# A change to a kernel

A Trainium2 kernel in Tile for eight cores. Each change is traced through the code before it is run; then its result is given, and at the end why.

## The inputs

From the reference program:

~~~python
D_MODEL = 1024
BATCH = 1
SEQ = 1024
DEPTH = 1
CHUNK = 64
NORM_EPS = 1e-6
NEG_INF = -1e30
SWA_HEADS = 8
SWA_KV_HEADS = 2
SWA_HEAD_DIM = 64
SWA_WINDOW = 128
SWA_WINDOW_CHUNKS = SWA_WINDOW // CHUNK
DIFF_HEADS = 4
DIFF_HEAD_DIM = 64
DIFF_Q_BLOCK = 128
A_Q = SWA_HEADS * SWA_HEAD_DIM
A_KV = SWA_KV_HEADS * SWA_HEAD_DIM
B_QK = DIFF_HEADS * 2 * DIFF_HEAD_DIM
B_V = DIFF_HEADS * 2 * DIFF_HEAD_DIM
N_BRANCHES = 2
GATE_W = N_BRANCHES * D_MODEL
SPLIT_WIDTHS = (A_Q, A_KV, A_KV, B_QK, B_QK, B_V, GATE_W)
IN_WIDTH = sum(SPLIT_WIDTHS)
PEER_HEADS = 8
PEER_N_KEYS = 128
PEER_EXPERTS = PEER_N_KEYS * PEER_N_KEYS
PEER_QUERY_DIM = 256
PEER_HALF = PEER_QUERY_DIM // 2
PEER_TOPK = 16
PEER_TOKEN_BLOCK = 128
kernel_name = "hybrid_swa_sink_diffattn_peer_block"
_drawn_inputs = setup_float32
def setup_float32(seed: int = 0) -> dict:
    key = jax.random.key(0)
    ks = jax.random.split(key, 18)
    D = D_MODEL
    nrm = lambda k, shape, s: jax.random.normal(k, shape, jnp.float32) * s
    return {
        "x": nrm(ks[0], (BATCH, SEQ, D), 1.0),
        "norm_mix_g": 1.0 + nrm(ks[1], (DEPTH, D), 0.02),
        "w_in": nrm(ks[2], (DEPTH, D, IN_WIDTH), D ** -0.5),
        "gate_bias": nrm(ks[3], (DEPTH, GATE_W), 0.1),
        "sinks": nrm(ks[4], (DEPTH, SWA_HEADS), 0.5),
        "diff_lambda": nrm(ks[5], (DEPTH, 4, DIFF_HEAD_DIM), 0.1),
        "diff_subln_g": 1.0 + nrm(ks[6], (DEPTH, 2 * DIFF_HEAD_DIM), 0.02),
        "w_up_a": nrm(ks[7], (DEPTH, A_Q, D), A_Q ** -0.5),
        "w_up_b": nrm(ks[8], (DEPTH, B_V, D), B_V ** -0.5),
        "w_out": nrm(ks[9], (DEPTH, D, D), D ** -0.5),
        "norm_ffn_g": 1.0 + nrm(ks[10], (DEPTH, D), 0.02),
        "peer_wq": nrm(ks[11], (DEPTH, D, PEER_HEADS * PEER_QUERY_DIM), D ** -0.5),
        "peer_subkeys": nrm(ks[12], (DEPTH, PEER_HEADS, 2, PEER_N_KEYS, PEER_HALF), PEER_HALF ** -0.5),
        "peer_u": nrm(ks[13], (DEPTH, PEER_EXPERTS, D), D ** -0.5),
        "peer_v": nrm(ks[14], (DEPTH, PEER_EXPERTS, D), PEER_HEADS ** -0.5),
        "norm_final_g": 1.0 + nrm(ks[15], (D,), 0.02),
    }
def setup_float32(seed=0):
    import zlib
    import numpy as np
    out = dict(_drawn_inputs(seed))
    spreads = {}
    factors = {'sinks': 6.239, 'diff_subln_g': 3.192, 'norm_final_g': 8.196, 'norm_ffn_g': 3.649}
    for name, (base, spread) in spreads.items():
        noise = np.random.default_rng([zlib.crc32(name.encode()), seed]).standard_normal(out[name].shape)
        drawn = base * np.exp(spread * noise) if base else spread * noise
        out[name] = __import__('jax').numpy.asarray(drawn.astype(out[name].dtype))
    for name, factor in factors.items():
        out[name] = (out[name] * factor).astype(out[name].dtype)
    return out
def setup_inputs():
    return {k: jnp.asarray(v).astype(jnp.bfloat16) for k, v in setup_float32(0).items()}
~~~

## The kernel

This version passes the check below. Parts that the changes do not touch are left out, as marked.

~~~python
# ... lines 1 to 3 stand in the diff
from concourse import mybir
BF = mybir.dt.bfloat16
F32 = mybir.dt.float32
I32 = mybir.dt.int32
ALU = mybir.AluOpType
ACTF = mybir.ActivationFunctionType
AX = mybir.AxisListType
GROUP = [list(range(8))]
EPS = 1e-6
# ... lines 13 to 23 left out
def _core_tables():
    ct = np.zeros((8, 128, 704), np.float32)
    aug = np.zeros((8, 33, 8, 4, 128), np.float32)
    q = np.arange(128)
    for c in range(8):
        s = 2.0 ** -(c + 1)
        k = np.arange(192) - 64
        b = -s * np.abs(q[:, None] - k[None, :])
# ... lines 32 to 48 left out
        aug[c, 2, :, 0, :] = (-d * 128.0 * np.arange(8))[:, None]
# ... lines 50 to 54 left out
    return ct.astype(ml_dtypes.bfloat16), aug.reshape(8, 33, 4096).astype(ml_dtypes.bfloat16)
SEGS = [(0, 0, 16), (1, 16, 8), (2, 24, 5), (3, 29, 4), (4, 33, 3)]
def _shared_tables():
    t = np.zeros((128, 128 + 240), np.float32)
    t[:, :128] = np.eye(128)
    p = np.arange(128)
    t[p, 128 + 112 + p % 16] = 1.0
    code = []
    for r1 in range(16):
        for r2 in range(16):
            if (r1 + 1) * (r2 + 1) <= 16:
                code.append(r1 * 16 + r2)
    assert len(code) == 50
    code = np.tile(np.array(code, np.int32), 8)
    return t.astype(ml_dtypes.bfloat16), np.broadcast_to(code, (128, 400)).copy()
def kernel(tc, ins, outs):
    nc = tc.nc
    ct_np, aug_np = _core_tables()
    sh_np, code_np = _shared_tables()
    ct_d = nc.inline_tensor(ct_np, name="core_tab")
# ... lines 75 to 80 stand in the diff
        tc.sbuf_pool(name="one", bufs=1) as one,
        tc.psum_pool(name="ps", bufs=8) as psp,
    ):
        def ps(name="ps"):
            return psp.tile([128, 512], F32, name=name, tag="ps")
        def psb(name="psb"):
            return psp.tile([128, 1024], BF, name=name, tag="ps")
        def send(cc, sem, out, in_, **kw):
            cc.remote_dma_broadcast_einops(out, in_, remote_sem=sem, **kw)
            cc.wait_inc(sem, 16, acquire=[out])
        def rsqrt(out, ss, scale, n, tag, p0=0, p1=128):
            v = one.tile([128, n], F32, name=tag + "_v")[p0:p1]
# ... lines 93 to 111 stand in the diff
            oR = fr.tile([128, 8, 192], BF, name="oR")
# ... lines 113 to 124 stand in the diff
                uv = ins["peer_u"][0].rearrange("(c p) d -> p c d", p=128)
                urs = {}
# ... lines 127 to 134 stand in the diff
                D.dma_start(out=ct[:], in_=ct_d[bass.ds(pid, 1), :, :].rearrange("a p n -> (a p) n"))
                sinkb = fr.tile([128, 1], BF, name="sinkb")
                D.dma_start(out=sinkb[:], in_=ins["sinks"][0:1, 0:1].to_broadcast([128, 1]))
                lamp = fr.tile([128, 256], BF, name="lamp")
                D.dma_start(out=lamp[:], in_=ins["diff_lambda"].rearrange("a b c -> a (b c)").to_broadcast([128, 256]))
                gsub = fr.tile([128, 1], BF, name="gsub")
                D.dma_start(out=gsub[:], in_=ins["diff_subln_g"].rearrange("a p -> p a"))
                gbias = fr.tile([128, 16], BF, name="gbias")
                D.dma_start(out=gbias[:], in_=ins["gate_bias"][0].rearrange("(c p) -> p c", p=128))
                wg = fr.tile([128, 8, 2048], BF, name="wg")
                wab = fr.tile([128, 8, 1024], BF, name="wab")
                wua, wub = wab[:, 0:4], wab[:, 4:8]
                wav = ins["w_up_a"][0].rearrange("(k p) n -> p k n", p=128)
                wbv = ins["w_up_b"][0].rearrange("(k p) n -> p k n", p=128)
                wov = ins["w_out"][0].rearrange("(k p) n -> p k n", p=128)
                later = []
                for i in range(8):
                    later.append(lambda i=i: D.dma_start(out=wg[:, :, 256 * i:256 * i + 256], in_=wq3[:, :, 2304 + 256 * i:2560 + 256 * i]))
                for k in range(2):
                    later.append(lambda k=k: D.dma_start(out=wua[:, 2 * k:2 * k + 2], in_=wav[:, 2 * k:2 * k + 2]))
# ... lines 155 to 176 stand in the diff
                        T.transpose(pt[:, k * 128:(k + 1) * 128], urs[i][:, k * 128:(k + 1) * 128], ident)
                    S.copy(uT[:, 0:4, i, :], pt[:, 0:512].rearrange("p (a b) -> p a b", a=4))
                    V.tensor_copy(out=uT[:, 4:8, i, :], in_=pt[:, 512:1024].rearrange("p (a b) -> p a b", a=4))
                    if later:
                        later.pop(0)()
                    if i + 4 < 16:
                        load_u(i + 4)
# ... lines 184 to 188 left out
                V.tensor_tensor(out=lprod[:], in0=lv[:, :, 0], in1=lv[:, :, 1], op=ALU.mult)
                lsum = fr.tile([128, 2], F32, name="lsum")
                V.tensor_reduce(out=lsum[:], in_=lprod[:], axis=AX.X, op=ALU.add)
                lexp = fr.tile([128, 2], F32, name="lexp")
                S.activation(lexp[:], lsum[:], ACTF.Exp)
                nlam = fr.tile([128, 1], F32, name="nlam")
                V.tensor_tensor(out=nlam[:], in0=lexp[:, 1:2], in1=lexp[:, 0:1], op=ALU.subtract)
                V.tensor_scalar(out=nlam[:], in0=nlam[:], scalar1=-0.2, scalar2=None, op0=ALU.add)
                gsub8 = fr.tile([128, 1], F32, name="gsub8")
                V.tensor_scalar(out=gsub8[:], in0=gsub[:], scalar1=0.8, scalar2=None, op0=ALU.mult)
                gbf = fr.tile([128, 16], F32, name="gbf")
# ... lines 200 to 207 stand in the diff
                        T.matmul(p[:], lhsT=wh[:, k, c0:c0 + 128], rhs=XN[:, k // 4, 4 * th:4 * th + 4, k % 4, :], start=(k == 0), stop=(k == 7))
                    pv = p[:].rearrange("p (a c) -> p a c", a=4)
                    S.activation(Tq[0:64, 4 * th:4 * th + 4, sq, :], pv[0:64], ACTF.Copy, scale=0.125)
                    V.tensor_copy(out=Tq[0:64, 4 * th:4 * th + 4, sk, :], in_=pv[64:128])
                def projv(r2):
                    p = ps()
                    for a in range(2):
                        for k in range(8):
                            T.matmul(p[:, a * 192:(a + 1) * 192], lhsT=XN[:, k // 4, 2 * r2 + a, k % 4, :], rhs=wh[:, k, 256:448], start=(k == 0), stop=(k == 7))
                    pv = p[:, 0:384].rearrange("p (a b) -> p a b", a=2)
                    V.tensor_copy(out=Vr[:, 2 * r2:2 * r2 + 2, 0:64], in_=pv[:, :, 0:64])
                    S.copy(Vr[:, 2 * r2:2 * r2 + 2, 65:193], pv[:, :, 64:192])
# ... lines 220 to 225 left out
                wo = fr.tile([128, 8, 1024], BF, name="wo", tag="XN")
                for k in range(4):
                    D.dma_start(out=wo[:, 2 * k:2 * k + 2], in_=wov[:, 2 * k:2 * k + 2])
                D.dma_start(out=wpq[:], in_=ins["peer_wq"][0].rearrange("(k p) n -> p k n", p=128))
                osrc = fr.tile([128, 8, 192], BF, name="osrc")
# ... lines 231 to 241 left out
                def swa_max(ii):
# ... lines 243 to 256 left out
                    sl = slice(2 * ii, 2 * ii + 2)
# ... lines 258 to 287 left out
                def diff_av(i):
# ... lines 289 to 294 left out
                    V.tensor_scalar(out=osrc[:, i, 64:192], in0=po[:, 0:128], scalar1=rc[:], scalar2=None, op0=ALU.mult)
                pws = {}
                def swa_exp(ii):
                    p = ps()
                    for h in range(2):
                        i = 2 * ii + h
                        o = h * 256
                        if i > 0:
                            T.matmul(p[:, o:o + 128], lhsT=Tq[0:97, i - 1, 3, :], rhs=Tq[0:97, i, 2, :], start=True, stop=False)
                            T.matmul(p[:, o:o + 128], lhsT=ident, rhs=ct[:, 320:448], start=False, stop=True)
                        T.matmul(p[:, o + 128:o + 256], lhsT=Tq[0:97, i, 3, :], rhs=Tq[0:97, i, 2, :], start=True, stop=False)
                        T.matmul(p[:, o + 128:o + 256], lhsT=ident, rhs=ct[:, 192:320], start=False, stop=True)
                    pw = pws[ii] = fr2.tile([128, 4, 128], BF, name="pw")
                    o = 1 if ii == 0 else 0
                    S.activation(pw[:, o:4].rearrange("p a b -> p (a b)"), p[:, o * 128:512], ACTF.Exp)
                def swa_av(ii):
                    pw = pws[ii]
                    po = ps()
                    for h in range(2):
                        i = 2 * ii + h
                        o = h * 65
                        if i > 0:
                            T.matmul(po[:, o:o + 65], lhsT=pw[:, 2 * h, :], rhs=Vr[:, i - 1, 0:65], start=True, stop=False)
                        T.matmul(po[:, o:o + 65], lhsT=pw[:, 2 * h + 1, :], rhs=Vr[:, i, 0:65], start=(i == 0), stop=True)
                    pov = po[:, 0:130].rearrange("p (a b) -> p a b", a=2)
                    den = fr2.tile([128, 2], F32, name="den")
# ... lines 321 to 364 stand in the diff
                rd = fr.tile([128, 4], F32, name="rd")
                rsqrt(rd[:], ssd[:], 1.0 / 128, 4, "nd")
                odn = fr.tile([128, 4, 128], BF, name="odn")
                V.tensor_tensor(out=odn[:], in0=od[:], in1=rd[:].unsqueeze(2).to_broadcast([128, 4, 128]), op=ALU.mult)
                oaT = fr.tile([128, 4, 128], BF, name="oaT")
                obT = fr.tile([128, 4, 128], BF, name="obT")
                pt = psb()
                for b in range(4):
                    T.transpose(pt[:, b * 128:(b + 1) * 128], oac[:, 2 * b:2 * b + 2, :].rearrange("p a b -> p (a b)"), ident)
                S.copy(oaT[:].rearrange("p a b -> p (a b)"), pt[:, 0:512])
                mT = fr.tile([128, 8, 128], BF, name="mT")
                def up(w, o, hf):
                    pp = ps()
                    for b in range(4):
                        c0 = (hf * 4 + b) * 128
                        for k in range(4):
                            T.matmul(pp[:, b * 128:(b + 1) * 128], lhsT=w[:, k, c0:c0 + 128], rhs=o[:, k, :], start=(k == 0), stop=(k == 3))
                    return pp
                pas = [up(wua, oaT, hf) for hf in range(2)]
                tas = []
                pt2 = psb()
                for b in range(4):
                    T.transpose(pt2[:, b * 128:(b + 1) * 128], odn[:, b, :], ident)
                V.tensor_scalar(out=obT[:].rearrange("p a b -> p (a b)"), in0=pt2[:, 0:512], scalar1=gsub8[:], scalar2=None, op0=ALU.mult)
                for hf in range(2):
                    ta = fr2.tile([128, 512], BF, name="ta")
                    V.scalar_tensor_tensor(out=ta[:], in0=gT[:, hf * 4:hf * 4 + 4, :].rearrange("p a b -> p (a b)"), scalar=1.0, in1=pas[hf][:], op0=ALU.add, op1=ALU.mult)
                    tas.append(ta)
                for hf in range(2):
                    pb2 = up(wub, obT, hf)
                    tb = fr2.tile([128, 512], BF, name="tb")
                    V.scalar_tensor_tensor(out=tb[:], in0=gT[:, 8 + hf * 4:12 + hf * 4, :].rearrange("p a b -> p (a b)"), scalar=1.0, in1=pb2[:], op0=ALU.add, op1=ALU.mult)
                    V.tensor_tensor(out=mT[:, hf * 4:hf * 4 + 4, :].rearrange("p a b -> p (a b)"), in0=tas[hf][:], in1=tb[:], op=ALU.add)
                ss2 = fr.tile([128, 2], F32, name="ss2")
                for hf in range(2):
                    p = ps()
                    for k in range(8):
                        T.matmul(p[:], lhsT=mT[:, k, :], rhs=wo[:, k, hf * 512:(hf + 1) * 512], start=(k == 0), stop=(k == 7))
                    V.scalar_tensor_tensor(out=x2[:, hf * 512:(hf + 1) * 512], in0=p[:], scalar=0.5, in1=xt[:, hf * 512:(hf + 1) * 512], op0=ALU.mult, op1=ALU.add)
                    S.activation(junk[:, hf * 512:(hf + 1) * 512], x2[:, hf * 512:(hf + 1) * 512], ACTF.Square, accum_out=ss2[:, hf:hf + 1])
# ... lines 405 to 411 stand in the diff
                    V.scalar_tensor_tensor(out=xn2[:, sl], in0=x2[:, sl], scalar=r2[:], in1=gffn[:, sl], op0=ALU.mult, op1=ALU.mult)
                for h in range(2):
                    pt = psb()
                    for k in range(4):
# ... lines 416 to 430 stand in the diff
            tc.sbuf_pool(name="bk3", bufs=3, reuse_waits="tile") as bk3,
        ):
            rR = bk.tile([128, 8, 3, 16], BF, name="rR")
            gds = [bk.tile([128, 8, 256], BF, name=f"gd{j}") for j in range(8)]
            H = bk.tile([128, 16, 1024], BF, name="H")
            iox = bk.tile([128, 128, 8], BF, name="iox")
# ... lines 437 to 448 stand in the diff
                for k in range(8):
# ... lines 450 to 525 stand in the diff
                pt = psb()
                for a in range(3):
# ... lines 528 to 542 stand in the diff
                                T.matmul(p[:, t * 128:(t + 1) * 128], lhsT=o2[:, :, 4 * q + t], rhs=o1[:, :, 4 * q + t], start=True, stop=True)
                            t0 = 8 * hf + 4 * q
                            ov = gs[:, :, :, t0:t0 + 4].rearrange("p s i t -> p t s i")
                            iv = p[:].rearrange("p (t s i) -> p t s i", t=4, s=8)
                            S.copy(ov, iv)
# ... lines 548 to 565 stand in the diff
                    tj = slice(16 * j, 16 * j + 16)
                    g4 = gds[j][:].rearrange("p r (i t) -> p i r t", i=16)
                    A[j] = bk3.tile([128, 16, 8, 16], BF, name="A", tag="ga")
                    V.tensor_tensor(out=A[j][:], in0=H[:].rearrange("p i (r t) -> p i r t", r=8)[:, :, :, tj], in1=g4, op=ALU.mult)
                def expert_out(j):
                    py = [ps(), ps()]
                    for i in range(16):
                        for hf in range(2):
                            T.matmul(py[hf][:], lhsT=A[j][:, i].rearrange("p r t -> p (r t)"), rhs=vt[:, i, 512 * hf:512 * hf + 512], start=(i == 0), stop=(i == 15))
                    ys = bk2.tile([128, 1024], BF, name="ys")
                    S.copy(ys[:, 0:512], py[0][:])
                    V.tensor_copy(out=ys[:, 512:1024], in_=py[1][:])
                    send(cc, cc.sems[j], yrt(j), ys[:], rearrange="R (S p) f -> S (R p) f")
# ... lines 579 to 599 stand in the diff
                        mask(j + 1)
                    expert_out(j)
# ... lines 602 to 604 stand in the diff
~~~

## The check

Each version is built for the chip and then run in the instruction-level simulator with its race detector on. The run must end, and the outputs must be finite and agree with the reference within bounds. A version can fail by a data race, a semaphore race, a deadlock, NaN or inf, wrong values, a read of memory that it has not written, or a refusal by the build. The simulator fills memory that was never written with NaN and refuses most reads of bytes that still belong to an earlier tile. Tile gives a tile its slot at its first write; tiles of one tag take their slots in the order in which the code first writes them, while other ready work may be reordered; a deadlock over slots is found when the kernel is built. The race detector takes semaphore waits and drains, with what follows from them, as order. Queue order serves between TensorE's matmuls and transposes, except in the row-tile case below; on another engine it does not order a compute instruction's write after an earlier compute instruction's read, whatever the distance. It also counts as data races, when nothing orders them, two engines on one PSUM bank and 32-partition quadrant, reads included; two matmuls from different row tiles of one tiling mode into one bank and quadrant; and two Pool instructions in which different Q7 cores both read or both write the same 16 partitions, the cores being counted from each operand's start partition. A wait on an engine's compute instruction covers its earlier compute instructions. Most reads of SBUF or PSUM bytes last written under another tensor's name are refused, padding included.

## Change 1, to the kernel above

~~~diff
--- before.py
+++ after.py
@@ -1,3 +1,4 @@
+import contextlib
 import numpy as np
 import ml_dtypes
 import concourse.bass as bass
@@ -75,6 +76,8 @@
     aug_d = nc.inline_tensor(aug_np, name="aug_tab")
     sh_d = nc.inline_tensor(sh_np, name="shared_tab")
     code_d = nc.inline_tensor(code_np, name="code_tab")
+    p32 = np.arange(128) % 32
+    msum_d = nc.inline_tensor((p32[:, None] == p32[None, :]).astype(np.float32), name="msum_tab")
     V, S, P, T, D = nc.vector, nc.scalar, nc.gpsimd, nc.tensor, nc.sync
     with (
         tc.manual_schedule(),
@@ -93,19 +96,24 @@
             t = one.tile([128, n], F32, name=tag + "_t")[p0:p1]
             V.tensor_scalar(out=v, in0=ss, scalar1=scale, scalar2=EPS, op0=ALU.mult, op1=ALU.add)
             V.tensor_scalar(out=out.bitcast(I32), in0=v.bitcast(I32), scalar1=-0.5, scalar2=1597463007.0, op0=ALU.mult, op1=ALU.add)
-            for _ in range(3):
-                V.tensor_tensor(out=t, in0=out, in1=out, op=ALU.mult)
-                V.tensor_tensor(out=t, in0=t, in1=v, op=ALU.mult)
+            for _ in range(2):
+                if n == 1:
+                    V.scalar_tensor_tensor(out=t, in0=out, scalar=v, in1=out, op0=ALU.mult, op1=ALU.mult)
+                else:
+                    V.tensor_tensor(out=t, in0=out, in1=out, op=ALU.mult)
+                    V.tensor_tensor(out=t, in0=t, in1=v, op=ALU.mult)
                 V.tensor_scalar(out=t, in0=t, scalar1=-0.5, scalar2=1.5, op0=ALU.mult, op1=ALU.add)
                 V.tensor_tensor(out=out, in0=out, in1=t, op=ALU.mult)
+        def warm(n, src):
+            pt = psb()
+            for i in range(n):
+                T.transpose(pt[:, 128 * (i % 8):128 * (i % 8) + 128], src, ident)
         sh = one.tile([128, 368], BF, name="sh")
         ident = sh[:, 0:128]
         uT = one.tile([128, 8, 16, 128], BF, name="uT", tag="uT")
-        wpq = one.tile([128, 8, 256], BF, name="wpq")
-        skr = one.tile([128, 2, 128], BF, name="skr")
-        skT = one.tile([128, 2, 128], BF, name="skT")
-        x2 = one.tile([128, 1024], F32, name="x2")
-        ssx = one.tile([128, 1], F32, name="ssx")
+        wp = one.tile([128, 8, 256], BF, name="wp")
+        x2q = [one.tile([128, 256], F32, name=f"x2q{q}") for q in range(4)]
+        msum = one.tile([128, 128], F32, name="msum")
         XT = [one.tile([128, 8, 4, 128], BF, name=f"XT{h}", tag=f"XT{h}") for h in range(2)]
         with tc.sbuf_pool(name="fr", bufs=1) as fr, tc.sbuf_pool(name="fr2", bufs=2) as fr2, tc.sbuf_pool(name="fr4", bufs=4) as fr4:
             XN = fr.tile([128, 2, 8, 4, 128], BF, name="XN", tag="XN")
@@ -113,12 +121,12 @@
             with tc.collective(replica_groups=GROUP, shared_outs=[XN[:], oR[:], XT[0][:], XT[1][:]], sems=5) as cc:
                 xt = fr.tile([128, 1024], BF, name="xt")
                 D.dma_start(out=xt[:], in_=ins["x"][0])
-                gmix = fr.tile([128, 1024], BF, name="gmix")
+                gmix = fr.tile([128, 1024], BF, name="gmix", tag="gmix")
                 D.dma_start(out=gmix[:], in_=ins["norm_mix_g"][0:1, :].to_broadcast([128, 1024]))
                 D.dma_start(out=sh[:], in_=sh_d[:, :])
                 pid = nc.sync.partition_id()
                 wq3 = ins["w_in"][0].rearrange("(k p) n -> p k n", p=128)
-                wh = fr.tile([128, 8, 448], BF, name="wh")
+                wh = fr.tile([128, 8, 448], BF, name="wh", tag="wh")
                 for (o, base, n, f) in ((0, 768, 64, 1), (64, 1280, 64, 1), (128, 0, 64, 1), (192, 512, 64, 4), (256, 640, 64, 4), (320, 1792, 128, 2)):
                     r = pid if f == 1 else pid // f
                     D.dma_start(out=wh[:, :, o:o + n], in_=wq3[:, :, base:base + n * 8 // f][:, :, bass.ds(r * n, n)])
@@ -127,8 +135,34 @@
                 def load_u(i):
                     urs[i] = fr4.tile([128, 1024], BF, name="ur")
                     D.dma_start(out=urs[i][:], in_=uv[:, i, :])
+                def hold(ap):
+                    V.memset(ap, 0.0)
+                wpq = fr.tile([128, 8, 256], BF, name="wpq")
+                skr = fr.tile([128, 2, 128], BF, name="skr")
+                x2 = fr.tile([128, 1024], F32, name="x2")
+                ssx = fr.tile([128, 1], F32, name="ssx")
+                junk = fr.tile([128, 1024], BF, name="junk", tag="junk")
+                ss1 = fr.tile([128, 1], F32, name="ss1")
+                S.activation(junk[:], xt[:], ACTF.Square, accum_out=ss1[:])
+                r1 = fr.tile([128, 1], F32, name="r1")
+                rsqrt(r1[:], ss1[:], 1.0 / 1024, 1, "n1")
+                xn = fr.tile([128, 1024], BF, name="xn", tag="xn")
+                xnT = fr.tile([128, 8, 128], BF, name="xnT")
+                for h in range(2):
+                    sl = slice(512 * h, 512 * h + 512)
+                    V.scalar_tensor_tensor(out=xn[:, sl], in0=xt[:, sl], scalar=r1[:], in1=gmix[:, sl], op0=ALU.mult, op1=ALU.mult)
+                for h in range(2):
+                    pt = psb()
+                    for k in range(4):
+                        T.transpose(pt[:, k * 128:(k + 1) * 128], xn[:, (4 * h + k) * 128:(4 * h + k + 1) * 128], ident)
+                    (S.copy if h == 0 else V.tensor_copy)(xnT[:, 4 * h:4 * h + 4].rearrange("p a b -> p (a b)"), pt[:, 0:512])
+                    send(cc, cc.sems[h], XN[:, h].rearrange("p r a b -> p r (a b)"), xnT[:, 4 * h:4 * h + 4].rearrange("p a b -> p (a b)"), repeat="R p f -> S p R f")
                 for i in range(4):
-                    load_u(i)
+                    urs[i] = fr4.tile([128, 1024], BF, name="ur")
+                hold(urs[0][:, 0:1])
+                for i in range(4):
+                    D.dma_start(out=urs[i][:], in_=uv[:, i, :])
+                warm(48, xn[:, 0:128])
                 Tq = fr.tile([128, 8, 4, 128], BF, name="Tq")
                 D.dma_start(out=Tq[64:97].rearrange("p a b c -> p (a b c)"), in_=aug_d[bass.ds(pid, 1), :, :].rearrange("a p n -> (a p) n"))
                 ct = fr.tile([128, 704], BF, name="ct")
@@ -155,22 +189,9 @@
                 for k in range(2):
                     later.append(lambda k=k: D.dma_start(out=wub[:, 2 * k:2 * k + 2], in_=wbv[:, 2 * k:2 * k + 2]))
                 gffn = fr.tile([128, 1024], BF, name="gffn")
+                later.append(lambda: D.dma_start(out=msum[:], in_=msum_d[:, :]))
                 later.append(lambda: D.dma_start(out=skr[:], in_=ins["peer_subkeys"][0, 0].rearrange("p n d -> n p d")))
                 later.append(lambda: D.dma_start(out=gffn[:], in_=ins["norm_ffn_g"][0:1, :].to_broadcast([128, 1024])))
-                junk = fr.tile([128, 1024], BF, name="junk")
-                ss1 = fr.tile([128, 1], F32, name="ss1")
-                S.activation(junk[:], xt[:], ACTF.Square, accum_out=ss1[:])
-                r1 = fr.tile([128, 1], F32, name="r1")
-                rsqrt(r1[:], ss1[:], 1.0 / 1024, 1, "n1")
-                xn = fr.tile([128, 1024], BF, name="xn")
-                xnT = fr.tile([128, 8, 128], BF, name="xnT")
-                V.scalar_tensor_tensor(out=xn[:], in0=xt[:], scalar=r1[:], in1=gmix[:], op0=ALU.mult, op1=ALU.mult)
-                for h in range(2):
-                    pt = psb()
-                    for k in range(4):
-                        T.transpose(pt[:, k * 128:(k + 1) * 128], xn[:, (4 * h + k) * 128:(4 * h + k + 1) * 128], ident)
-                    (V.tensor_copy if h == 0 else S.copy)(xnT[:, 4 * h:4 * h + 4].rearrange("p a b -> p (a b)"), pt[:, 0:512])
-                    send(cc, cc.sems[h], XN[:, h].rearrange("p r a b -> p r (a b)"), xnT[:, 4 * h:4 * h + 4].rearrange("p a b -> p (a b)"), repeat="R p f -> S p R f")
                 def trans_u(i):
                     pt = psb()
                     for k in range(8):
@@ -200,8 +221,6 @@
                 V.tensor_scalar(out=gbf[:], in0=gbias[:], scalar1=0.5, scalar2=None, op0=ALU.mult)
                 sinkf = fr.tile([128, 1], F32, name="sinkf")
                 V.tensor_copy(out=sinkf[:], in_=sinkb[:])
-                for i in range(4):
-                    trans_u(i)
                 def proj(th, c0, sq, sk):
                     p = ps()
                     for k in range(8):
@@ -321,44 +340,55 @@
                     V.tensor_tensor(out=den[:].unsqueeze(2), in0=pov[:, :, 64:65], in1=sexp[:, 2 * ii:2 * ii + 2].unsqueeze(2), op=ALU.add)
                     V.reciprocal(den[:], den[:])
                     V.tensor_tensor(out=osrc[:, 2 * ii:2 * ii + 2, 0:64], in0=pov[:, :, 0:64], in1=den[:].unsqueeze(2).to_broadcast([128, 2, 64]), op=ALU.mult)
+                gT = fr.tile([128, 16, 128], F32, name="gT")
+                def gate(c4):
+                    p = ps()
+                    for k in range(8):
+                        T.matmul(p[:, 0:128], lhsT=wg[:, k, c4 * 128:(c4 + 1) * 128], rhs=xnT[:, k, :], start=(k == 0), stop=(k == 7))
+                    S.activation(gT[:, c4, :], p[:, 0:128], ACTF.Tanh, bias=gbf[:, c4:c4 + 1], scale=0.5)
                 items = []
                 for ii in range(4):
                     items.append((lambda ii=ii: swa_max(ii), lambda ii=ii: put_negmax([(nms[:, 2 * ii + h:2 * ii + h + 1], 2 * ii + h) for h in range(2)], 2), lambda ii=ii: swa_exp(ii), lambda ii=ii: swa_av(ii)))
                 for i in range(8):
                     items.append((lambda i=i: diff_max(i), lambda i=i: put_negmax([(nmd[:, i:i + 1], i)], 0), lambda i=i: diff_exp(i), lambda i=i: diff_av(i)))
                 n = len(items)
-                nu = 4
-                for t in range(n + 4):
+                nu = 0
+                for t in range(n + 3):
                     if t < n:
                         items[t][0]()
+                    if nu < 14:
+                        trans_u(nu)
+                        nu += 1
                     if 0 <= t - 1 < n:
                         items[t - 1][1]()
+                    if t >= 3:
+                        gate(t - 3)
                     if 0 <= t - 2 < n:
                         items[t - 2][2]()
                     if 0 <= t - 3 < n:
                         items[t - 3][3]()
-                    if t % 2 == 1 and nu < 12 and t > 2:
-                        trans_u(nu)
-                        nu += 1
+                send(cc, cc.sems[2], oR[:], osrc[:], rearrange="R p S f -> S p R f")
+                for c4 in range(n, 16):
+                    gate(c4)
                 while later:
                     later.pop(0)()
-                send(cc, cc.sems[2], oR[:], osrc[:], rearrange="R p S f -> S p R f")
-                gT = fr.tile([128, 16, 128], F32, name="gT")
-                for q4 in range(4):
-                    p = ps()
-                    for b in range(4):
-                        c4 = q4 * 4 + b
-                        for k in range(8):
-                            T.matmul(p[:, b * 128:(b + 1) * 128], lhsT=wg[:, k, c4 * 128:(c4 + 1) * 128], rhs=xnT[:, k, :], start=(k == 0), stop=(k == 7))
-                    for b in range(4):
-                        c4 = q4 * 4 + b
-                        S.activation(gT[:, c4, :], p[:, b * 128:(b + 1) * 128], ACTF.Tanh, bias=gbf[:, c4:c4 + 1], scale=0.5)
+                skT = fr.tile([128, 2, 128], BF, name="skT")
+                pt = psb()
+                for b in range(2):
+                    T.transpose(pt[:, b * 128:(b + 1) * 128], skr[:, b, :], ident)
+                V.tensor_copy(out=skT[:].rearrange("p a b -> p (a b)"), in_=pt[:, 0:256])
+                wqT = fr.tile([128, 2, 1024], BF, name="wqT", tag="wh")
+                for b in range(2):
+                    pt = psb()
+                    for k in range(8):
+                        T.transpose(pt[:, k * 128:(k + 1) * 128], wpq[:, k, b * 128:(b + 1) * 128], ident)
+                    S.copy(wqT[:, b, :], pt[:])
                 om = oR[:].rearrange("p (h m) f -> p h m f", m=2)
                 oac = fr.tile([128, 8, 64], BF, name="oac")
                 S.copy(oac[:], oR[:, :, 0:64])
-                od = fr.tile([128, 4, 128], F32, name="od")
+                od = fr.tile([128, 4, 128], F32, name="od", tag="gmix")
                 V.scalar_tensor_tensor(out=od[:], in0=om[:, :, 1, 64:192], scalar=nlam[:], in1=om[:, :, 0, 64:192], op0=ALU.mult, op1=ALU.add)
-                osq = fr.tile([128, 4, 128], F32, name="osq")
+                osq = fr.tile([128, 4, 128], F32, name="osq", tag="junk")
                 ssd = fr.tile([128, 4], F32, name="ssd")
                 V.tensor_tensor(out=osq[:], in0=od[:], in1=od[:], op=ALU.mult)
                 V.tensor_reduce(out=ssd[:], in_=osq[:], axis=AX.X, op=ALU.add)
@@ -405,7 +435,7 @@
                 V.tensor_tensor(out=ssx[:], in0=ss2[:, 0:1], in1=ss2[:, 1:2], op=ALU.add)
                 r2 = fr.tile([128, 1], F32, name="r2")
                 rsqrt(r2[:], ssx[:], 1.0 / 1024, 1, "n2")
-                xn2 = fr.tile([128, 1024], BF, name="xn2")
+                xn2 = fr.tile([128, 1024], BF, name="xn2", tag="xn")
                 x2T = fr.tile([128, 8, 128], BF, name="x2T")
                 for h in range(2):
                     sl = slice(512 * h, 512 * h + 512)
@@ -416,15 +446,23 @@
                         T.transpose(pt[:, k * 128:(k + 1) * 128], xn2[:, (4 * h + k) * 128:(4 * h + k + 1) * 128], ident)
                     (V.tensor_copy if h == 1 else S.copy)(x2T[:, 4 * h:4 * h + 4].rearrange("p a b -> p (a b)"), pt[:, 0:512])
                     send(cc, cc.sems[3 + h], XT[h][:].rearrange("p r a b -> p r (a b)"), x2T[:, 4 * h:4 * h + 4].rearrange("p a b -> p (a b)"), repeat="R p f -> S p R f")
+                for k2 in range(4):
+                    p = ps()
+                    for a in range(2):
+                        for b in range(2):
+                            k = 2 * k2 + a
+                            T.matmul(p[:, a * 256 + b * 128:a * 256 + b * 128 + 128], lhsT=wqT[:, b, k * 128:(k + 1) * 128], rhs=skT[:, b, :], start=True, stop=True)
+                    V.tensor_copy(out=wp[:, 2 * k2:2 * k2 + 2, :].rearrange("p a b -> p (a b)"), in_=p[:])
                 while nu < 16:
                     trans_u(nu)
                     nu += 1
-                pt = psb()
-                for b in range(2):
-                    T.transpose(pt[:, b * 128:(b + 1) * 128], skr[:, b, :], ident)
-                V.tensor_copy(out=skT[:].rearrange("p a b -> p (a b)"), in_=pt[:, 0:256])
+                for q in range(4):
+                    for c in range(4):
+                        S.copy(x2q[q][32 * c:32 * c + 32, :], x2[32 * q:32 * q + 32, 256 * c:256 * c + 256])
+                warm(16, xn2[:, 0:128])
         def xk(k, r0, r1):
             return XT[k // 4][:, r0:r1, k % 4, :]
+        rtx = contextlib.ExitStack()
         with (
             tc.sbuf_pool(name="bk", bufs=1, reuse_waits="tile") as bk,
             tc.sbuf_pool(name="bk2", bufs=2, reuse_waits="tile") as bk2,
@@ -437,12 +475,14 @@
             codei = bk.tile([128, 400], I32, name="codei")
             keyi = bk.tile([128, 512], I32, name="keyi")
             ior = bk.tile([128, 16, 16], BF, name="ior")
-            gfin = bk.tile([128, 1024], BF, name="gfin")
+            gfin = bk.tile([128, 256], BF, name="gfin")
+            rt = rtx.enter_context(tc.sbuf_pool(name="rt", bufs=1, reuse_waits="tile"))
             P.iota(keyi[:], pattern=[[0, 4], [1, 128]], base=0, channel_multiplier=0)
             P.iota(ior[:], pattern=[[1, 16], [0, 16]], base=0, channel_multiplier=0, allow_small_or_imprecise_dtypes=True)
             P.iota(iox[:], pattern=[[1, 128], [0, 8]], base=0, channel_multiplier=0, allow_small_or_imprecise_dtypes=True)
             D.dma_start(out=codei[:], in_=code_d[:, :])
-            D.dma_start(out=gfin[:], in_=ins["norm_final_g"].rearrange("(a n) -> a n", a=1).to_broadcast([128, 1024]))
+            for c in range(4):
+                D.dma_start(out=gfin[32 * c:32 * c + 32, :], in_=ins["norm_final_g"].rearrange("(a n) -> a n", a=1)[:, 256 * c:256 * c + 256].to_broadcast([32, 256]))
             def hidden(n):
                 i, th = n // 2, n % 2
                 p = ps()
@@ -450,76 +490,79 @@
                     T.matmul(p[:], lhsT=uT[:, k, i, :], rhs=xk(k, 4 * th, 4 * th + 4), start=(k == 0), stop=(k == 7))
                 S.activation(H[:, i, 512 * th:512 * th + 512], p[:], ACTF.Gelu)
             with tc.collective(replica_groups=GROUP, shared_outs=[rR[:]] + [g[:] for g in gds], sems=9) as cc:
-                qT = bk.tile([128, 2, 1024], BF, name="qT", tag="qm")
-                pq = [ps() for _ in range(4)]
-                for k in range(8):
-                    for b in range(2):
-                        for th in range(2):
-                            T.matmul(pq[b * 2 + th][:], lhsT=wpq[:, k, b * 128:(b + 1) * 128], rhs=xk(k, 4 * th, 4 * th + 4), start=(k == 0), stop=(k == 7))
-                for th in range(2):
-                    S.copy(qT[:, 0, 512 * th:512 * th + 512], pq[th][:])
-                    V.tensor_copy(out=qT[:, 1, 512 * th:512 * th + 512], in_=pq[2 + th][:])
-                sE = bk.tile([128, 8, 2, 128], F32, name="sE", tag="vt")
-                hidden(0)
+                sE = rt.tile([128, 8, 2, 128], F32, name="sE")
+                VT = rt.tile([128, 8, 2, 16], F32, name="VT")
                 for t2 in range(4):
                     p = ps()
                     for a in range(2):
-                        for b in range(2):
-                            o = (a * 2 + b) * 128
-                            T.matmul(p[:, o:o + 128], lhsT=qT[:, b, (2 * t2 + a) * 128:(2 * t2 + a + 1) * 128], rhs=skT[:, b, :], start=True, stop=True)
+                        for k in range(8):
+                            T.matmul(p[:, a * 256:a * 256 + 256], lhsT=XT[k // 4][:, 2 * t2 + a, k % 4, :], rhs=wp[:, k, :], start=(k == 0), stop=(k == 7))
                     V.scalar_tensor_tensor(out=sE[:, 2 * t2:2 * t2 + 2].rearrange("p a b c -> p (a b c)").bitcast(I32), in0=p[:].bitcast(I32), scalar=-128, in1=keyi[:], op0=ALU.bitwise_and, op1=ALU.bitwise_or)
-                VT = bk.tile([128, 8, 2, 16], F32, name="VT")
-                for t in range(8):
-                    for b in range(2):
+                    tb = [(t, b) for t in (2 * t2, 2 * t2 + 1) for b in range(2)]
+                    for t, b in tb:
                         V.max(out=VT[:, t, b, 0:8], in_=sE[:, t, b, :])
+                    for t, b in tb:
                         V.match_replace(out=sE[:, t, b, :], in_to_replace=VT[:, t, b, 0:8], in_values=sE[:, t, b, :], imm_value=-3.0e38)
+                    for t, b in tb:
                         V.max(out=VT[:, t, b, 8:16], in_=sE[:, t, b, :])
-                cand = bk.tile([128, 8, 50], F32, name="cand")
+                ki = rt.tile([128, 8, 2, 16], I32, name="ki")
+                V.tensor_scalar(out=ki[:].rearrange("p a b c -> p (a b c)"), in0=VT[:].rearrange("p a b c -> p (a b c)").bitcast(I32), scalar1=127, scalar2=None, op0=ALU.bitwise_and)
+                kbx = [rt.tile([128, 8, 16, 16], BF, name=f"kbx{c}") for c in range(2)]
+                for n in range(4):
+                    hidden(n)
+                for c in range(2):
+                    S.copy(kbx[c][:], ki[:, :, c, :].unsqueeze(3).to_broadcast([128, 8, 16, 16]))
+                cand = rt.tile([128, 8, 50], F32, name="cand")
                 for (ra, o, n) in SEGS:
                     V.tensor_tensor(out=cand[:, :, o:o + n], in0=VT[:, :, 1, 0:n], in1=VT[:, :, 0, ra:ra + 1].to_broadcast([128, 8, n]), op=ALU.add)
                 V.tensor_tensor(out=cand[:, :, 36:42].rearrange("p a (b c) -> p a b c", b=3), in0=VT[:, :, 1, 0:2].unsqueeze(2).to_broadcast([128, 8, 3, 2]), in1=VT[:, :, 0, 5:8].unsqueeze(3).to_broadcast([128, 8, 3, 2]), op=ALU.add)
                 V.tensor_tensor(out=cand[:, :, 42:50], in0=VT[:, :, 0, 8:16], in1=VT[:, :, 1, 0:1].to_broadcast([128, 8, 8]), op=ALU.add)
                 cf = cand[:].rearrange("p a b -> p (a b)").bitcast(I32)
                 V.scalar_tensor_tensor(out=cf, in0=cf, scalar=-256, in1=codei[:], op0=ALU.bitwise_and, op1=ALU.bitwise_or)
-                best = bk.tile([128, 8, 16], F32, name="best")
-                for t in range(8):
-                    V.max(out=best[:, t, 0:8], in_=cand[:, t, :])
-                    V.match_replace(out=cand[:, t, :], in_to_replace=best[:, t, 0:8], in_values=cand[:, t, :], imm_value=-3.0e38)
-                    V.max(out=best[:, t, 8:16], in_=cand[:, t, :])
+                best = rt.tile([128, 8, 16], F32, name="best")
+                for t4 in range(2):
+                    ts = range(4 * t4, 4 * t4 + 4)
+                    for t in ts:
+                        V.max(out=best[:, t, 0:8], in_=cand[:, t, :])
+                    for t in ts:
+                        V.match_replace(out=cand[:, t, :], in_to_replace=best[:, t, 0:8], in_values=cand[:, t, :], imm_value=-3.0e38)
+                    for t in ts:
+                        V.max(out=best[:, t, 8:16], in_=cand[:, t, :])
                 rsrc = bk.tile([128, 8, 3, 16], BF, name="rsrc")
-                bs = bk.tile([128, 8, 16], F32, name="bs")
+                bs = rt.tile([128, 8, 16], F32, name="bs")
                 V.tensor_tensor(out=bs[:], in0=best[:], in1=best[:, :, 0:1].to_broadcast([128, 8, 16]), op=ALU.subtract)
-                be = bk.tile([128, 8, 16], F32, name="be")
-                for n in range(1, 17):
+                be = rt.tile([128, 8, 16], F32, name="be")
+                for n in range(4, 8):
                     hidden(n)
                 S.activation(be[:], bs[:], ACTF.Exp)
-                ri = bk.tile([128, 2, 128], I32, name="ri")
+                ri = rt.tile([128, 2, 128], I32, name="ri")
                 bi = best[:].rearrange("p a b -> p (a b)").bitcast(I32)
                 V.tensor_scalar(out=ri[:, 0], in0=bi, scalar1=255, scalar2=4, op0=ALU.bitwise_and, op1=ALU.logical_shift_right)
                 V.tensor_scalar(out=ri[:, 1], in0=bi, scalar1=15, scalar2=None, op0=ALU.bitwise_and)
-                rb = bk.tile([128, 2, 8, 16], BF, name="rb")
+                rb = rt.tile([128, 2, 8, 16], BF, name="rb")
                 V.tensor_copy(out=rb[:].rearrange("p a b c -> p (a b c)"), in_=ri[:].rearrange("p a b -> p (a b)"))
-                ki = bk.tile([128, 8, 2, 16], I32, name="ki")
-                V.tensor_scalar(out=ki[:].rearrange("p a b c -> p (a b c)"), in0=VT[:].rearrange("p a b c -> p (a b c)").bitcast(I32), scalar1=127, scalar2=None, op0=ALU.bitwise_and)
-                kb = bk.tile([128, 8, 2, 16], BF, name="kb")
-                V.tensor_copy(out=kb[:].rearrange("p a b c -> p (a b c)"), in_=ki[:].rearrange("p a b c -> p (a b c)"))
-                for c2 in range(2):
-                    mk = bk.tile([128, 8, 16, 16], BF, name="mk", tag="qm")
-                    V.tensor_tensor(out=mk[:], in0=rb[:, c2].unsqueeze(2).to_broadcast([128, 8, 16, 16]), in1=ior[:].unsqueeze(1).to_broadcast([128, 8, 16, 16]), op=ALU.is_equal)
-                    V.tensor_tensor(out=mk[:], in0=mk[:], in1=kb[:, :, c2, :].unsqueeze(3).to_broadcast([128, 8, 16, 16]), op=ALU.mult)
-                    for w in (8, 4, 2):
-                        V.tensor_tensor(out=mk[:, :, 0:w, :], in0=mk[:, :, 0:w, :], in1=mk[:, :, w:2 * w, :], op=ALU.add)
-                    V.tensor_tensor(out=rsrc[:, :, c2, :], in0=mk[:, :, 0, :], in1=mk[:, :, 1, :], op=ALU.add)
-                bsum = bk.tile([128, 8], F32, name="bsum")
+                mk = [rt.tile([128, 8, 16, 16], BF, name=f"mk{c}") for c in range(2)]
+                for c in range(2):
+                    V.tensor_tensor(out=mk[c][:], in0=rb[:, c].unsqueeze(2).to_broadcast([128, 8, 16, 16]), in1=ior[:].unsqueeze(1).to_broadcast([128, 8, 16, 16]), op=ALU.is_equal)
+                for c in range(2):
+                    V.tensor_tensor(out=mk[c][:], in0=mk[c][:], in1=kbx[c][:], op=ALU.mult)
+                for w in (8, 4, 2):
+                    for c in range(2):
+                        V.tensor_tensor(out=mk[c][:, :, 0:w, :], in0=mk[c][:, :, 0:w, :], in1=mk[c][:, :, w:2 * w, :], op=ALU.add)
+                for c in range(2):
+                    V.tensor_tensor(out=rsrc[:, :, c, :], in0=mk[c][:, :, 0, :], in1=mk[c][:, :, 1, :], op=ALU.add)
+                bsum = rt.tile([128, 8], F32, name="bsum")
                 V.tensor_reduce(out=bsum[:], in_=be[:], axis=AX.X, op=ALU.add)
                 V.reciprocal(bsum[:], bsum[:])
                 V.tensor_tensor(out=rsrc[:, :, 2, :], in0=be[:], in1=bsum[:].unsqueeze(2).to_broadcast([128, 8, 16]), op=ALU.mult)
                 send(cc, cc.sems[0], rR[:].rearrange("p r a b -> p r (a b)"), rsrc[:].rearrange("p r a b -> p r (a b)"), rearrange="R p S f -> S p R f")
-                vt = bk.tile([128, 16, 1024], BF, name="vt", tag="vt")
+                rtx.close()
+                vp = rtx.enter_context(tc.sbuf_pool(name="vp", bufs=1, reuse_waits="tile"))
+                vt = vp.tile([128, 16, 1024], BF, name="vt")
                 vv = ins["peer_v"][0].rearrange("(c p) d -> p c d", p=128)
                 for i in range(16):
                     D.dma_start(out=vt[:, i, :], in_=vv[:, i, :])
-                for n in range(17, 22):
+                for n in range(8, 16):
                     hidden(n)
                 rc3 = bk.tile([128, 3, 8, 16], BF, name="rc3")
                 V.tensor_copy(out=rc3[:], in_=rR[:].rearrange("p r a b -> p a r b"))
@@ -528,15 +571,27 @@
                     T.transpose(pt[:, a * 128:(a + 1) * 128], rc3[:, a].rearrange("p r b -> p (r b)"), ident)
                 iT = bk.tile([128, 3, 128], BF, name="iT")
                 V.tensor_copy(out=iT[:].rearrange("p a b -> p (a b)"), in_=pt[:, 0:384])
+                hi = bk.tile([128, 128], I32, name="hi")
+                V.tensor_copy(out=hi[:], in_=iT[:, 0])
+                V.tensor_scalar(out=hi[:], in0=hi[:], scalar1=4, scalar2=None, op0=ALU.logical_shift_right)
+                hl = bk.tile([128, 2, 128], BF, name="hl")
+                V.tensor_copy(out=hl[:, 0], in_=hi[:])
+                V.scalar_tensor_tensor(out=hl[:, 1], in0=hl[:, 0], scalar=-16.0, in1=iT[:, 0], op0=ALU.mult, op1=ALU.add)
                 def gating(j):
                     gs = bk3.tile([128, 8, 16, 16], BF, name="gs", tag="ga")
+                    tg = slice(16 * j, 16 * j + 16)
+                    oa = bk2.tile([128, 8, 16], BF, name="oa")
+                    ob = bk2.tile([128, 16, 16], BF, name="ob")
+                    V.tensor_tensor(out=oa[:], in0=ior[:, 0:8], in1=hl[:, 0, tg].unsqueeze(1).to_broadcast([128, 8, 16]), op=ALU.is_equal)
+                    V.tensor_tensor(out=ob[:], in0=ior[:], in1=hl[:, 1, tg].unsqueeze(1).to_broadcast([128, 16, 16]), op=ALU.is_equal)
+                    V.tensor_tensor(out=oa[:], in0=oa[:], in1=iT[:, 2, tg].unsqueeze(1).to_broadcast([128, 8, 16]), op=ALU.mult)
                     for hf in range(2):
                         o1 = bk2.tile([128, 128, 8], BF, name="o1")
                         o2 = bk2.tile([128, 128, 8], BF, name="o2")
                         tj = slice(16 * j + 8 * hf, 16 * j + 8 * hf + 8)
-                        V.tensor_tensor(out=o1[:], in0=iox[:], in1=iT[:, 0, tj].unsqueeze(1).to_broadcast([128, 128, 8]), op=ALU.is_equal)
-                        V.tensor_tensor(out=o1[:], in0=o1[:], in1=iT[:, 2, tj].unsqueeze(1).to_broadcast([128, 128, 8]), op=ALU.mult)
+                        th = slice(8 * hf, 8 * hf + 8)
                         V.tensor_tensor(out=o2[:], in0=iox[:], in1=iT[:, 1, tj].unsqueeze(1).to_broadcast([128, 128, 8]), op=ALU.is_equal)
+                        V.tensor_tensor(out=o1[:].rearrange("p (a b) t -> p a b t", a=8), in0=oa[:, :, th].unsqueeze(2).to_broadcast([128, 8, 16, 8]), in1=ob[:, :, th].unsqueeze(1).to_broadcast([128, 8, 16, 8]), op=ALU.mult)
                         for q in range(2):
                             p = ps()
                             for t in range(4):
@@ -548,18 +603,14 @@
                     send(cc, cc.sems[1 + j], gds[j][:], gs[:].rearrange("p s i t -> p s (i t)"), rearrange="R p S f -> S p R f")
                 for j in range(8):
                     gating(j)
-                    if j < 5:
-                        hidden(22 + 2 * j)
-                        hidden(23 + 2 * j)
+                    hidden(16 + 2 * j)
+                    hidden(17 + 2 * j)
             yr = [one.tile([128, 4, 1024], BF, name=f"yr{h}", tag=f"XT{h}") for h in range(2)]
-            oall = one.tile([128, 8, 1024], BF, name="oall", tag="uT")
-            of = bk.tile([128, 1024], BF, name="of")
-            jq = bk.tile([128, 1024], BF, name="jq", tag="qm")
-            ss3 = bk.tile([128, 2], F32, name="ss3")
-            r3 = bk.tile([128, 1], F32, name="r3")
-            outv = outs[0][0].rearrange("(r p) d -> p r d", p=128)
+            oall = one.tile([128, 4, 8, 256], BF, name="oall", tag="uT")
+            jq = bk.tile([128, 256], BF, name="jq")
+            outv = outs[0][0].rearrange("(r q t) (c f) -> q c t r f", r=8, q=4, c=4)
             yrt = lambda j: yr[j // 4][:, j % 4, :]
-            with tc.collective(replica_groups=GROUP, shared_outs=[yrt(j) for j in range(8)] + [oall[32 * q:32 * q + 32] for q in range(4)], sems=12) as cc:
+            with tc.collective(replica_groups=GROUP, shared_outs=[yrt(j) for j in range(8)] + [oall[:, q] for q in range(4)], sems=12) as cc:
                 acc = {}
                 A = {}
                 def mask(j):
@@ -579,21 +630,23 @@
                 def gather_y(j):
                     q = j // 2
                     if j % 2 == 0:
-                        acc[q] = [ps(), ps()]
-                    for hf in range(2):
-                        T.matmul(acc[q][hf][:], lhsT=sh[:, 240 - 16 * j:368 - 16 * j], rhs=yrt(j)[:, 512 * hf:512 * hf + 512], start=(j % 2 == 0), stop=(j % 2 == 1))
+                        acc[q] = ps()
+                    for c in range(4):
+                        m0 = 32 * c + 16 * (j % 2)
+                        T.matmul(acc[q][:, 0:256], lhsT=sh[:, 240 - m0:368 - m0], rhs=yrt(j)[:, 256 * c:256 * c + 256], start=(j % 2 == 0 and c == 0), stop=(j % 2 == 1 and c == 3))
                     if j % 2 == 0:
                         return
-                    a, b = 32 * q, 32 * q + 32
-                    for hf in range(2):
-                        sl = slice(512 * hf, 512 * hf + 512)
-                        V.tensor_tensor(out=x2[a:b, sl], in0=acc[q][hf][a:b, :], in1=x2[a:b, sl], op=ALU.add)
-                        S.activation(jq[a:b, sl], x2[a:b, sl], ACTF.Square, accum_out=ss3[a:b, hf:hf + 1])
-                    V.tensor_tensor(out=ssx[a:b], in0=ss3[a:b, 0:1], in1=ss3[a:b, 1:2], op=ALU.add)
-                    rsqrt(r3[a:b], ssx[a:b], 1.0 / 1024, 1, f"n3{q}", a, b)
-                    V.scalar_tensor_tensor(out=of[a:b], in0=x2[a:b], scalar=r3[a:b], in1=gfin[a:b], op0=ALU.mult, op1=ALU.mult)
-                    send(cc, cc.sems[8 + q], oall[a:b], of[a:b], repeat="R p f -> S p R f")
-                    D.dma_start(out=outv[a:b], in_=oall[a:b])
+                    ssq = bk2.tile([128, 1], F32, name="ssq")
+                    V.tensor_tensor(out=x2q[q][:], in0=acc[q][:, 0:256], in1=x2q[q][:], op=ALU.add)
+                    S.activation(jq[:], x2q[q][:], ACTF.Square, accum_out=ssq[:])
+                    T.matmul(acc[q][:, 256:257], lhsT=msum[:], rhs=ssq[:], start=True, stop=True)
+                    r3 = bk2.tile([128, 1], F32, name="r3")
+                    rsqrt(r3[:], acc[q][:, 256:257], 1.0 / 1024, 1, "n3")
+                    of = bk2.tile([128, 256], BF, name="of")
+                    V.scalar_tensor_tensor(out=of[:], in0=x2q[q][:], scalar=r3[:], in1=gfin[:], op0=ALU.mult, op1=ALU.mult)
+                    send(cc, cc.sems[8 + q], oall[:, q], of[:], repeat="R p f -> S p R f")
+                    for c in range(4):
+                        D.dma_start(out=outv[q, c], in_=oall[32 * c:32 * c + 32, q])
                 mask(0)
                 for j in range(8):
                     if j < 7:
@@ -602,3 +655,4 @@
                     if j > 0:
                         gather_y(j - 1)
                 gather_y(7)
+            rtx.close()
~~~

### Trace

1. Hunks in order.
 - Imports gain `contextlib`; a DRAM table `msum_d` [128,128] F32 appears.
 - `rsqrt` runs two Newton trips, with a fused op when `n == 1`; `warm` writes PSUM tiles that nobody reads.
 - Pool `one`: `wp`, `x2q[0..3]`, `msum` come in; `wpq`, `skr`, `skT`, `x2`, `ssx` move to `fr`.
 - Tags are added: `gmix`, `wh`, `junk`, `xn`. The first norm and its two sends move ahead of the `ur` loads, and `hold` writes one column of `urs[0]`.
 - `later` gains the `msum` load. The four early `trans_u` calls go.
 - `gate(c4)` is spread over the attention loop; the send on `cc.sems[2]` moves ahead of `while later`; `wqT` takes tag `wh`, `od` tag `gmix`, `osq` tag `junk`, `xn2` tag `xn`.
 - `wp` is formed from `wqT` and `skT`; `x2` is copied into `x2q`.
 - Routing uses pool `rt`, closed before pool `vp` opens for `vt`; `hidden` is redistributed.
 - `gating` factors the one-hot into `oa` and `ob`. The tail uses `x2q`, `msum`, `ssq` and a new `oall` layout.

2. `rsqrt` precision. Do two trips suffice? The bit-trick seed is within about 3.5 percent. One Newton trip leaves about 1.5·e² = 0.0018, the second about 5e-6. That is far below bf16 rounding. `scalar=v` is a [128,1] F32 pointer operand, legal on VectorE. In the tail, `ss` is `acc[q][:, 256:257]`, the only PSUM tensor input of its instruction, which the Trainium skill's PSUM page allows.

3. `ur` loads. `hold(urs[0][:, 0:1])` is the first write of `urs[0]`, and the DMA overwrites the whole tile afterwards. `urs[1..3]` get their first write from their DMAs in order. Four slots hold indices 0 to 3, and `load_u(i + 4)` follows `trans_u(i)`. No byte is read before its DMA.

4. `later` and `gate`. The list is 8 `wg`, 2 `wua`, 2 `wub`, `msum`, `skr`, `gffn`: 15 entries. `trans_u` runs at t = 0..13 and pops one each time. `gate(0)` at t = 3 needs `wg` chunk 0, and chunks 0 to 3 are issued by then. `gate(8)` at t = 11 needs chunk 4, already issued. `gate(11)` at t = 14 needs chunk 5; `gate(12..15)` need 6 and 7, issued at t = 7. The last entry is popped by `while later`, before `skr` is transposed. `nu` ends at 14 and the last two `trans_u` calls run later. Closed.

5. Tag `wh`. `wh` is 8·448·2 = 7168 bytes, `wqT` 4096. The printed readers of `wh` are `proj` and `projv`, whose uses feed `Tq` and `Vr` before the attention items. Nothing printed touches `wh` after `wqT`'s first write, so its release can come first.

6. Tag `gmix`. `gmix` is read only by the two `scalar_tensor_tensor` ops that make `xn`. `od`, 4·128·4 = 2048 bytes, equals `gmix`'s 2048. Its last reader is long past. Tag `xn`: `xn` is read by eight transposes and `warm(48, xn[:, 0:128])`, all before `xn2`. Both release in time.

7. Tag `junk`. The diff writes `junk = fr.tile([128, 1024], BF, name="junk", tag="junk")` and `osq = fr.tile([128, 4, 128], F32, name="osq", tag="junk")`. Pool `fr` has `bufs=1`, so one slot of 2048 bytes serves both. Is `junk` finished when `osq` is first written? Its first use is the Square of `xt` with `accum_out=ss1[:]`. A second use remains in unchanged code: `S.activation(junk[:, hf * 512:(hf + 1) * 512], x2[:, hf * 512:(hf + 1) * 512], ACTF.Square, accum_out=ss2[:, hf:hf + 1])`. No printed line rebinds `junk` between the two, so this writes the old tile.

8. Order of that second use. `osq` is first written by `V.tensor_tensor(out=osq[:], in0=od[:], in1=od[:], op=ALU.mult)`. Then `ssd` reduces `osq`, `rd` comes from `ssd`, `odn` from `rd`, `pt2` and `obT` from `odn`, `tb` and `mT` from `obT`, `x2` from `mT` and `wo`. Only then does the Square read `x2` and write `junk`. A tile's release depends on all its accessors, so `junk` is released only after both late Squares, hf = 0 and hf = 1.

9. The cycle. `osq`'s first write needs the only `junk` slot; the slot needs the late Squares; they need `x2`; `x2` needs `osq`. In the version before, `junk` and `osq` had separate default tags, so no such wait existed. Could another slot serve? `bufs=1` excludes it. Could reordering free it? The chain is data dependence, so no order satisfies it.

10. Routing and pools. `rt` closes before `vp` opens in the same stack, after its last reader was issued, and both opt into `reuse_waits="tile"`. `hidden` is called for 0..3, 4..7, 8..15, then 16+2j and 17+2j for j = 0..7: 32 calls, each index once.

11. `gating`. The index is split as high = idx >> 4 and low = idx − 16·high, both exact in bf16. `oa` covers 8 values, `ob` 16, and the product viewed as `"p (a b) t -> p a b t"` fills 128 rows. The gate weight is folded into `oa`. Shapes agree.

12. The tail. `m0 = 32 * c + 16 * (j % 2)` runs from 0 to 112, so the slice starts between 240 and 128, inside `sh`'s 368 columns. The group starts at even j, c = 0 and ends at odd j, c = 3. The `msum` matmul with `start=True` clears the bank's bits only after that group has ended, and no later add hits those columns. It reads `ssq`, which depends on VectorE's read of the bank, so it is ordered. `outv[q, c]` and `oall[32c:32c+32, q]` are both [32, 8, 256].

13. Forecast. Every other place closes; the tail's bank reuse is held by the `ssq` dependence. The shared slot of `junk` and `osq` is a cycle on every schedule and is met while slots are allotted at build time, before any run. The one reservation is an unseen rebinding of `junk` in omitted lines, for which nothing printed speaks. A deadlock is expected.

Verdict before the run: it deadlocks (chance of passing: 8 in 100).

### Result

The version deadlocked.

~~~text
concourse.bass_interp.DeadlockException: Deadlock detected!
Tile osq_1147 (needed by I-1149, InstTensorTensor from kernel.py::393) is waiting for a slot of tag 'junk' of pool 'fr' (bufs=1); all of that tag's slots are held by junk_144.
If the tiles on a line above must be live at the same time, raise bufs= for their tag or give some of them another tag.
Core 0, ins I-1150, InstTensorReduce from kernel.py::394 deadlocked waiting for instruction I-1149, InstTensorTensor from kernel.py::393 to complete in instruction I-1150
Core 0, ins I-1154, InstTensorScalarPtr from kernel.py::97 deadlocked waiting for instruction I-1150, InstTensorReduce from kernel.py::394 to complete in instruction I-1154
Core 0, ins I-1155, InstTensorScalarPtr from kernel.py::98 deadlocked waiting for instruction I-1154, InstTensorScalarPtr from kernel.py::97 to complete in instruction I-1155
Core 0, ins I-1156, InstTensorTensor from kernel.py::103 deadlocked waiting for instruction I-1155, InstTensorScalarPtr from kernel.py::98 to complete in instruction I-1156
Core 0, ins I-1157, InstTensorTensor from kernel.py::104 deadlocked waiting for instruction I-1156, InstTensorTensor from kernel.py::103 to complete in instruction I-1157
Core 0, ins I-1157, InstTensorTensor from kernel.py::104 deadlocked waiting for instruction I-1154, InstTensorScalarPtr from kernel.py::97 to complete in instruction I-1157
Core 0, ins I-1158, InstTensorScalarPtr from kernel.py::105 deadlocked waiting for instruction I-1157, InstTensorTensor from kernel.py::104 to complete in instruction I-1158
Core 0, ins I-1159, InstTensorTensor from kernel.py::106 deadlocked waiting for instruction I-1155, InstTensorScalarPtr from kernel.py::98 to complete in instruction I-1159
Core 0, ins I-1159, InstTensorTensor from kernel.py::106 deadlocked waiting for instruction I-1156, InstTensorTensor from kernel.py::103 to complete in instruction I-1159
Core 0, ins I-1159, InstTensorTensor from /opt
~~~

## Trying a fix

Steps 7 to 9 found this fault: `osq_1147`, needed by I-1149, waits for the one `junk` slot of `fr` (`bufs=1`), held by `junk_144`. Its slot must come from a tile already finished: `xn`, also 2048 bytes, whose readers precede `osq` and whose successor `xn2` follows it.

~~~diff
--- before.py
+++ after.py
@@ -389,5 +389,5 @@
                 od = fr.tile([128, 4, 128], F32, name="od", tag="gmix")
                 V.scalar_tensor_tensor(out=od[:], in0=om[:, :, 1, 64:192], scalar=nlam[:], in1=om[:, :, 0, 64:192], op0=ALU.mult, op1=ALU.add)
-                osq = fr.tile([128, 4, 128], F32, name="osq", tag="junk")
+                osq = fr.tile([128, 4, 128], F32, name="osq", tag="xn")
                 ssd = fr.tile([128, 4], F32, name="ssd")
                 V.tensor_tensor(out=osq[:], in0=od[:], in1=od[:], op=ALU.mult)
~~~

The `xn` slot is first written as `xn`, `osq`, `xn2`. The transposes and `warm(48, xn[:, 0:128])` need nothing of `osq`, and its reduce needs nothing of `xn2`, so the cycle is gone. `junk` keeps its slot for the late Squares, and `fr` gains no bytes. What remains is a fault hidden by the early stop: the `rt` and `vp` pools, or the accuracy of `wp` rounded to bf16. Passing is more likely than not. Chance of passing: 77 in 100.

The patched version passed the check.

The run confirms that the build ends and that the whole patched version passes in the simulator; it was not run on a chip. The patch cures the cycle. It gives up only the pairing of `junk` with `osq`; `osq` still shares a slot, and `xn2` already followed it by data. "Its slot must come from a tile already finished" is too strong: a slot of its own would also break the cycle, space allowing.

## Why change 1 failed

The deciding rule is that tiles of one tag share `bufs` slots, and a tile is released only after all its accessors, a write to scratch included. It comes from how Tile allots slots. Before the change `junk` and `osq` had default tags, so each had its own slot and the late Squares did not hold back `osq`.

On a chip. The build stops while the instructions are being ordered, so no program exists and nothing reaches a chip.

The trace in hindsight. Steps 7 to 9 decided it, and they hold. In step 4, by the printed order, chunk 6 is issued at t = 6 and only chunk 7 at t = 7, which changes nothing there. The result settles the doubt over an unseen rebinding of `junk`, since the tile with the earlier id still holds the slot. The patched version keeps the shared tags `gmix`, `xn` and `wh`, with `osq` now between `xn` and `xn2`; its pass agrees with steps 5 and 6.

To carry over. When a change puts two tiles on one tag in a `bufs=1` pool, find every later access to the older tile, unchanged scratch writes included, and check that none depends on the newer tile, directly or through other instructions.
